# A change to a kernel

A Trainium2 kernel in Tile. Each change is traced through the code before it is run; then its result is given, and at the end why.

## The inputs

From the reference program:

~~~python
D_MODEL = 1024
BATCH = 1
SEQ = 512
DEPTH = 2
HEAD_DIM = 64
A_HEADS = 8
A_KV_HEADS = 2
B_GROUPS = ((128, 1), (512, 4), (2048, 16))
B_HEADS_PER_GROUP = 4
B_HEADS = len(B_GROUPS) * B_HEADS_PER_GROUP
GRID_W = 64
ROPE_THETA = 10000.0
Q_BLOCK = 128
N_EXPERTS = 16
N_GROUPS = 4
EXPERTS_PER_GROUP = N_EXPERTS // N_GROUPS
TOP_K = 2
D_EXPERT = 256
LN_EPS = 1e-5
RMS_EPS = 1e-6
DN_ALPHA = (2.0 * DEPTH) ** 0.25
DN_BETA = (8.0 * DEPTH) ** -0.25
A_Q = A_HEADS * HEAD_DIM
A_KV = A_KV_HEADS * HEAD_DIM
B_W = B_HEADS * HEAD_DIM
B_OUT = B_HEADS_PER_GROUP * HEAD_DIM
N_IN = A_Q + 2 * A_KV + 3 * B_W + 2 * D_MODEL
IN_SPLITS = (A_Q, A_Q + A_KV, A_Q + 2 * A_KV, A_Q + 2 * A_KV + B_W,
             A_Q + 2 * A_KV + 2 * B_W, A_Q + 2 * A_KV + 3 * B_W)
kernel_name = "hybrid_gqa_dilated_moe_encoder"
_drawn_inputs = setup_inputs
def setup_inputs(seed: int = 0) -> dict:
    key = jax.random.key(seed)
    ks = jax.random.split(key, 24)
    f32 = jnp.float32
    n = lambda k, shape, sc: jax.random.normal(k, shape, f32) * sc
    d = D_MODEL
    return {
        "x": n(ks[0], (BATCH, SEQ, d), 1.0),
        "c": n(ks[1], (BATCH, d), 1.0),
        "w_ada": n(ks[2], (DEPTH, d, 6 * d), 0.5 * d ** -0.5),
        "b_ada": n(ks[3], (DEPTH, 6 * d), 0.02),
        "w_in": n(ks[4], (DEPTH, d, N_IN), d ** -0.5),
        "q_norm_g": 1.0 + n(ks[5], (DEPTH, HEAD_DIM), 0.02),
        "k_norm_g": 1.0 + n(ks[6], (DEPTH, HEAD_DIM), 0.02),
        "w_branch_a": n(ks[7], (DEPTH, A_Q, d), A_Q ** -0.5),
        "w_branch_b": n(ks[8], (DEPTH, B_OUT, d), B_OUT ** -0.5),
        "w_out": n(ks[9], (DEPTH, d, d), DN_BETA * d ** -0.5),
        "ln1_g": 1.0 + n(ks[10], (DEPTH, d), 0.02),
        "ln1_b": n(ks[11], (DEPTH, d), 0.02),
        "w_router": n(ks[12], (d, N_EXPERTS), d ** -0.5),
        "router_bias": n(ks[13], (N_EXPERTS,), 0.01),
        "w_exp_gate": n(ks[14], (DEPTH, N_EXPERTS, d, D_EXPERT), d ** -0.5),
        "w_exp_up": n(ks[15], (DEPTH, N_EXPERTS, d, D_EXPERT), d ** -0.5),
        "w_exp_down": n(ks[16], (DEPTH, N_EXPERTS, D_EXPERT, d), DN_BETA * D_EXPERT ** -0.5),
        "ln2_g": 1.0 + n(ks[17], (DEPTH, d), 0.02),
        "ln2_b": n(ks[18], (DEPTH, d), 0.02),
    }
def setup_inputs(seed=0):
    import zlib
    import numpy as np
    out = dict(_drawn_inputs(seed))
    spreads = {}
    factors = {'b_ada': 4.042, 'q_norm_g': 25.739, 'k_norm_g': 25.245, 'router_bias': 3.338}
    for name, (base, spread) in spreads.items():
        noise = np.random.default_rng([zlib.crc32(name.encode()), seed]).standard_normal(out[name].shape)
        drawn = base * np.exp(spread * noise) if base else spread * noise
        out[name] = __import__('jax').numpy.asarray(drawn.astype(out[name].dtype))
    for name, factor in factors.items():
        out[name] = (out[name] * factor).astype(out[name].dtype)
    return out
~~~

## The kernel

This version passes the check below. Parts that the changes do not touch are left out, as marked.

~~~python
from contextlib import ExitStack
import numpy as np
import concourse.bass as bass
import concourse.tile as tile
from concourse import mybir
F32 = mybir.dt.float32
F32R = mybir.dt.float32r
BF16 = mybir.dt.bfloat16
I32 = mybir.dt.int32
AF = mybir.ActivationFunctionType
OP = mybir.AluOpType
X = mybir.AxisListType.X
PSUM = bass.MemoryType.PSUM
DRAM = bass.MemoryType.DRAM
P = 128
S = 512
D = 1024
NT = S // P
DEPTH = 2
HD = 64
NE = 16
NG = 4
CAP = 128
LIM = CAP
ALPHA = float((2.0 * DEPTH) ** 0.25)
LN_EPS = 1e-5
RMS_EPS = 1e-6
FAR = 1.0e6
NEG = -1.0e30
_COLS = {}
def constants():
    parts = []
    off = [0]
    def add(name, a):
        a = np.asarray(a, np.float32).reshape(P, -1)
        _COLS[name] = (off[0], a.shape[1])
        off[0] += a.shape[1]
        parts.append(a)
# ... lines 39 to 42 left out
    row = np.repeat(np.arange(S // 64), 64).astype(np.float32)
    col = np.tile(np.arange(64), S // 64).astype(np.float32)
# ... lines 45 to 51 left out
    slope = np.exp2(-8.0 * np.arange(1, 13) / 12).astype(np.float32)
    def bias(g, dist, valid):
        b = -slope[4 * g:4 * g + 4, None, None] * dist[None].astype(np.float32)
        b = np.where(valid[None], b, np.float32(NEG))
        return b[[0, 2, 1, 3]].transpose(1, 0, 2)
# ... lines 57 to 61 left out
    add("eid", np.tile(np.arange(NE), (P, 1)))
    add("tokv", np.stack([2 * (np.arange(NT)[None, :] * P + p[:, None]) + k for k in range(2)], 1))
    add("enc4", np.tile(4 - np.arange(16) % 4, (P, 1)))
# ... lines 65 to 70 left out
def build(tc, A, out, dbg=None):
    nc = tc.nc
    dbg = dbg or {}
    with ExitStack() as es:
        pool = lambda **k: es.enter_context(tc.tile_pool(**k))
        cst = pool(name="cst", bufs=1)
        wp = pool(name="wp", bufs=2)
        fp = pool(name="fp", bufs=NF4)
        rp = pool(name="rp", bufs=NROW)
        ep = pool(name="ep", bufs=NE8)
        sp = pool(name="sp", bufs=5)
        sm = pool(name="sm", bufs=4)
        ps = pool(name="ps", bufs=1, space=PSUM)
        dr = pool(name="dr", bufs=1, space=DRAM)
        V, ACT, PE, PO, SY = nc.vector, nc.scalar, nc.tensor, nc.gpsimd, nc.sync
        def f4(name, shape, dt=F32):
            return fp.tile([P] + list(shape), dt, tag="f4", name=name)
        def e8(name, shape, dt=F32):
            return ep.tile([P] + list(shape), dt, tag="e8", name=name)
        def sc(name, shape, dt=F32, p=P):
            return sp.tile([p] + list(shape), dt, tag="sc", name=name)
        def small(name, shape, dt=F32, bufs=4, p=P):
            return sm.tile([p] + list(shape), dt, tag=name, name=name, bufs=bufs)
        def pmm(shape, name="mm"):
            return ps.tile(shape, F32, tag="mm", name=name, bufs=2)
        def ptp(shape, name="tp", dt=F32):
            return ps.tile(shape, dt, tag="tp", name=name, bufs=2)
        def pat(shape, name="at"):
            return ps.tile(shape, F32, tag="at", name=name, bufs=4)
        def dump(name, ap, view):
            if name in dbg:
                SY.dma_start(view(dbg[name]), ap)
        csrc = A["consts"]
        ct = {}
        for n in ("ident", "ones", "eid", "tokv", "enc4", "sel", "mhalf"):
            o, w = _COLS[n]
            t = cst.tile([P, w], F32, name="c_" + n)
            ACT.dma_start(t, csrc[:, o:o + w])
            ct[n] = t
        ident, ones = ct["ident"], ct["ones"]
        identr = cst.tile([P, P], F32R, name="identr")
        V.tensor_copy(identr, ident)
        trib = cst.tile([P, P], BF16, name="trib")
        PO.dma_start(trib, csrc[:, _COLS["tri"][0]:_COLS["tri"][0] + P])
        oneb = cst.tile([P, P], BF16, name="oneb")
# ... lines 116 to 119 left out
        tokv = cst.tile([P, 2, NT], I32, name="tokv")
        V.tensor_copy(tokv, ct["tokv"].rearrange("p (k t) -> p k t", k=2))
        farv = cst.tile([P, NE], I32, name="farv")
        V.memset(farv, 1 << 20)
        cond = cst.tile([P, 8], F32, name="cond")
        craw = cst.tile([P, 8], F32, name="craw")
# ... lines 126 to 128 left out
        brows = cst.tile([P, P], F32, name="brows")
        ACT.dma_start(brows[0:96, :], A["b_ada"].rearrange("l (c n) -> (l c) n", n=P))
        wrt = cst.tile([P, 8, NE], F32, name="wrt")
        ACT.dma_start(wrt, A["w_router"].rearrange("(k p) e -> p k e", p=P))
        rbias = cst.tile([P, NE], F32, name="rbias")
        ACT.dma_start(rbias, A["router_bias"][None, :].to_broadcast([P, NE]))
        y2 = dr.tile([2 * S, D], F32, name="y2")
        moddr = {(l, k): dr.tile([1, D], F32, name=f"mod{l}_{k}") for l in range(DEPTH) for k in range(6)}
        xdr = dr.tile([S, D], F32, name="xdr")
        def wraw(src, shape, name="raw"):
            raw = wp.tile([P] + shape, F32, tag="raw", name=name, bufs=NRAW)
            SY.dma_start(raw, src)
            return raw
        def wsplit(src, shape, big=False):
            raw = wraw(src, shape)
            a = shape[0]
            h = a // 2
            hs = []
            if big:
                Hb = e8("wHb", shape, F32R)
                Lb = e8("wLb", shape, F32R)
            for i in range(2):
                s = slice(i * h, (i + 1) * h)
                if big:
                    H, L = Hb[:, s], Lb[:, s]
                else:
                    H = wp.tile([P, h] + shape[1:], F32R, tag="wH", name="wH", bufs=NWH)
                    L = wp.tile([P, h] + shape[1:], F32R, tag="wL", name="wL", bufs=NWH)
                ACT.copy(H, raw[:, s])
                V.tensor_sub(L, raw[:, s], H.bitcast(F32))
                hs.append((H, L))
            return lambda k, c: tuple(z[:, k % h, c] for z in hs[k // h])
        def gemm3(o, ks, lf, rf):
            n = len(ks)
            for i, k in enumerate(ks):
                lH, lL = lf(k)
                rH, rL = rf(k)
                PE.matmul(o, lhsT=lH, rhs=rH, start=(i == 0), stop=False)
                PE.matmul(o, lhsT=lH, rhs=rL, start=False, stop=False)
                PE.matmul(o, lhsT=lL, rhs=rH, start=False, stop=(i == n - 1))
        def row_load(src):
            r = rp.tile([P, D], F32, tag="row", name="row")
            ACT.dma_start(r, src.to_broadcast([P, D]))
            return r
        def ada_acc(l, c):
            acc = sc("acc", [512])
            for h in range(2):
                raw = wraw(A["w_ada"][l, h * 512:(h + 1) * 512, c * 512:(c + 1) * 512]
                           .rearrange("(k p) n -> p k n", p=P), [4, 512], name="araw")
                for k in range(4):
                    ck = cond[:, 4 * h + k:4 * h + k + 1]
                    if h == 0 and k == 0:
                        V.tensor_scalar(acc, raw[:, k, :], ck, None, op0=OP.mult)
                    else:
                        V.scalar_tensor_tensor(acc, raw[:, k, :], ck, acc, op0=OP.mult, op1=OP.add)
            return acc
        def ada_sum(l, c, m):
            acc = ada_acc(l, c)
            p = pmm([P, 512], "adap")
            PE.matmul(p[0:m, :], lhsT=ones[:, 0:m], rhs=acc, start=True, stop=False)
            for i in range(4):
                j = 48 * l + 4 * c + i
                PE.matmul(p[0:m, i * P:(i + 1) * P], lhsT=ident[0:96, j:j + 1].to_broadcast([96, m]), rhs=brows[0:96, :],
                          start=False, stop=(i == 3))
            return p
        def ada_now(l, kind):
            r = rp.tile([P, D], F32, tag="row", name="row")
            for i in range(2):
                p = ada_sum(l, 2 * kind + i, P)
                if kind in (1, 4):
                    V.tensor_scalar(r[:, i * 512:(i + 1) * 512], p, 1.0, None, op0=OP.add)
                else:
                    V.tensor_copy(r[:, i * 512:(i + 1) * 512], p)
            return r
        def ada_later(l, kind, i):
            p = ada_sum(l, 2 * kind + i, 1)
            r = sc("adar", [512])
            if kind in (1, 4):
                V.tensor_scalar(r[0:1, :], p[0:1, :], 1.0, None, op0=OP.add)
            else:
                V.tensor_copy(r[0:1, :], p[0:1, :])
            PO.dma_start(moddr[l, kind][:, i * 512:(i + 1) * 512], r[0:1, :])
        def pool_rsqrt(name, src, eps, mult, n):
            r = small(name, [n])
            PO.tensor_scalar(r, src, mult, eps, op0=OP.mult, op1=OP.add)
            PO.tensor_tensor(r, r, mhalf[:, :n], op=OP.pow)
            return r
        def norm(src, name, g, b):
            st = small("st", [2, 6])
            for i in range(2):
                V.bn_stats(st[:, i, :], src[:, i * 512:(i + 1) * 512])
            mv = small("mv", [2])
            V.bn_aggr(mv, st.rearrange("p a b -> p (a b)"))
            r = pool_rsqrt("rstd", mv[:, 1:2], LN_EPS, 1.0, 1)
            n = f4(name, [D])
            V.scalar_tensor_tensor(n, src, mv[:, 0:1], g, op0=OP.subtract, op1=OP.mult)
            V.scalar_tensor_tensor(n, n, r, b, op0=OP.mult, op1=OP.add)
            return n
        def transposes(src, dst, n, w=P):
            for i in range(n):
                PE.transpose(dst[:, i, :], src(i), ident)
        def split_ps(p, H, L):
            ACT.copy(H, p)
            V.tensor_sub(L, p, H.bitcast(F32))
        def tcols(t):
            return slice(t * P, (t + 1) * P)
        def layer(l, xt):
# ... lines 236 to 252 left out
            def hcol(k, s):
                return hH[k // 2][:, k % 2, s], hL[k // 2][:, k % 2, s]
            def wblk(c):
                return wsplit(w_in[:, c:c + 256].rearrange("(k p) n -> p k n", p=P), [8, 256])
# ... lines 257 to 276 left out
            for b in range(3):
                W = wblk(256 * b)
                for t in range(NT):
                    p = pmm([P, 256])
                    gemm3(p, range(8), lambda k: hcol(k, tcols(t)), lambda k: W(k, slice(0, 256)))
                    if b < 2:
                        ACT.copy(qk[t][:, 256 * b:256 * b + 256], p)
                    else:
                        ACT.copy(qk[t][:, 512:640], p[:, 0:128])
                        ACT.copy(vA[:, t, :], p[:, 128:256])
            todo = [(l, k, i) for k in (2, 3, 4, 5) for i in range(2)]
            if l + 1 < DEPTH:
                todo += [(l + 1, k, i) for k in (1, 0) for i in range(2)]
            def ada_step():
                if todo:
                    ada_later(*todo.pop(0))
            qB, kB, vB = [], [], []
            def perm(ap, g, b):
                if g == 0:
                    return ap[..., tcols(b)]
                return ap.rearrange("p (t c) -> p c t", c=4)[:, b, :]
            def fill_b():
                for g in range(3):
                    qkb = e8("qkB", [4, S])
                    for which, lst in ((0, qB), (1, kB)):
                        W = wblk(768 + 768 * which + 256 * g)
                        dst = qkb[:, 2 * which:2 * which + 2, :]
                        for c in range(2):
                            p = pmm([P, S])
                            gemm3(p, range(8), lambda k: W(k, slice(c * P, (c + 1) * P)),
                                  lambda k: hcol(k, slice(0, S)))
# ... lines 308 to 311 left out
                    W = wblk(2304 + 256 * g)
# ... lines 313 to 330 left out
            def fill_g():
                for j in range(4):
                    dst = e8("gate", [4, S])
                    for b in range(2):
                        W = wblk(3072 + 512 * j + 256 * b)
                        for c in range(2):
                            p = pmm([P, S])
                            gemm3(p, range(8), lambda k: W(k, slice(c * P, (c + 1) * P)), lambda k: hcol(k, slice(0, S)))
                            ACT.copy(dst[:, 2 * b + c, :], p)
                            yield
                        ada_step()
                    gates.append(dst)
            fillb, fillg = fill_b(), fill_g()
            def step(f, n=1):
                for _ in range(n):
                    next(f, None)
# ... lines 347 to 394 left out
            PR, AV = {}, {}
# ... lines 396 to 409 left out
            def a_trans(h, t):
                if t == 0:
                    AV[h] = [rp.tile([P, 2, S], F32, tag="row", name=f"pT{i}") for i in range(2)]
                pT = AV[h]
                pp = PR.pop((h, t))
                p = ptp([P, 4, P])
                transposes(lambda i: pp[:, i * P:(i + 1) * P], p, 4)
                ACT.copy(pT[0][:, :, tcols(t)], p[:, 0:2, :])
                V.tensor_copy(pT[1][:, :, tcols(t)], p[:, 2:4, :])
            def a_out(h):
                kv = h // 4
                pT = AV.pop(h)
                o = 64 * (h % 2)
                if h % 2 == 0:
                    AV["p"] = pat([P, S], "av")
                av = AV["p"]
                for kt in range(NT):
                    PE.matmul(av[o:o + 64, :], lhsT=vA[:, kt, kv * HD:(kv + 1) * HD], rhs=pT[kt // 2][:, kt % 2, :],
                              start=(kt == 0), stop=(kt == NT - 1))
                if h % 2 == 1:
                    ACT.copy(aT[h // 4][:, (h // 2) % 2, :], av)
            units = [(h, t) for h in range(8) for t in range(NT)]
            LAG = 2
# ... lines 433 to 442 left out
            for i in range(4):
                dump(f"aT{l}", aT[i // 2][:, i % 2, :], lambda a: a[i * P:(i + 1) * P])
            step(fillb, 100)
            biasB = []
            for g, w in ((0, 1024), (1, 1024)):
                o = _COLS[f"bias{g}"][0]
                bt = rp.tile([P, w], F32, tag="row", name="biasB")
                ACT.dma_start(bt, csrc[:, o:o + w])
                for q in range(g + 1):
                    biasB.append(bt[:, q * 512:(1024 if g == 0 else q * 512 + 512)].rearrange("p (i k) -> p i k", i=4))
            nmB = small("nmB", [3, NT, 4], bufs=1)
            dB = small("dB", [3, NT, 4], bufs=1)
            oB = []
            for g in range(3):
                oacc = [pat([P, S], f"ob{i}") for i in range(2)]
                for b in range(NT):
                    if g == 0:
                        lo, hi = max(0, P * b - 64), min(S, P * b + 192)
                        w = hi - lo
                        j0 = lo - (P * b - 64)
                    for u in range(2):
                        step(fillg)
                        hs = (u, u + 2)
                        o = 64 * u
                        wid = w if g == 0 else P
                        s = pat([P, 2, 256], "sB")
                        for ii in range(2):
                            lq = perm(qB[g][o:o + 64, ii, :], g, b)
                            rk = kB[g][o:o + 64, ii, lo:hi] if g == 0 else perm(kB[g][o:o + 64, ii, :], g, b)
                            PE.matmul(s[:, ii, 0:wid], lhsT=lq, rhs=rk, start=True, stop=True)
                        z = sc("zB", [2, wid])
                        bs = biasB[g][:, 2 * u:2 * u + 2, j0:j0 + wid] if g == 0 else biasB[g][:, 2 * u:2 * u + 2, :]
                        V.tensor_add(z, s[:, :, 0:wid], bs)
                        V.tensor_reduce(nmB[:, g, b, 2 * u:2 * u + 2], z, axis=X, op=OP.max, negate=True)
                        for ii in range(2):
                            j = 2 * u + ii
                            ACT.activation(z[:, ii, :], z[:, ii, :], AF.Exp, bias=nmB[:, g, b, j:j + 1],
                                           accum_out=dB[:, g, b, j:j + 1])
                        if g == 0:
                            segs = []
                            for sidx in (b, b + 1):
                                slo, shi = max(0, P * sidx - 64), min(S, P * sidx + 64)
                                segs.append((sidx, slo - lo, shi - slo))
                        else:
                            segs = [(b, 0, P)]
                        ns = len(segs)
                        p = ptp([P, 2, ns, P])
                        for ii in range(2):
                            for si, (sidx, c0, cw) in enumerate(segs):
                                PE.transpose(p[0:cw, ii, si, :], z[:, ii, c0:c0 + cw], ident)
                        pT = sc("pTB", [2, ns, P])
                        if all(cw == P for _, _, cw in segs):
                            ACT.copy(pT, p)
                        else:
                            for si, (sidx, c0, cw) in enumerate(segs):
                                ACT.copy(pT[0:cw, :, si, :], p[0:cw, :, si, :])
                        for ii, i in enumerate(hs):
                            for si, (sidx, c0, cw) in enumerate(segs):
                                vt = vB[g][0][0:cw, sidx, i * HD:(i + 1) * HD] if sidx < 4 else vB[g][1][0:cw, i * HD:(i + 1) * HD]
                                PE.matmul(oacc[ii][o:o + 64, tcols(b)], lhsT=vt, rhs=pT[0:cw, ii, si, :],
                                          start=(si == 0), stop=(si == ns - 1))
                ob = f4("oB", [2, S])
                for i in range(2):
                    if g == 0:
                        ACT.copy(ob[:, i, :], oacc[i])
                    else:
                        ACT.copy(ob[:, i, :].rearrange("p (t c) -> p c t", c=4), oacc[i].rearrange("p (c t) -> p c t", c=4))
                oB.append(ob)
            st4 = [[f4(f"st{i}{j}", [2, S])[0:4] for j in range(2)] for i in range(2)]
            rows = [[st4[i][0][:, 0, :], st4[i][0][:, 1, :], st4[i][1][:, 0, :]] for i in range(2)]
            for src, dst in ((nmB, rows[0]), (dB, rows[1])):
                for g in range(3):
                    p = ptp([P, S])
                    for b in range(NT):
                        PE.transpose(perm(p[0:4, :], g, b), src[:, g, b, :], ident)
                    ACT.copy(dst[g], p[0:4, :])
            nM, zt = st4[0][1][:, 1, :], st4[1][1][:, 1, :]
            V.tensor_tensor(nM, rows[0][0], rows[0][1], op=OP.min)
            V.tensor_tensor(nM, nM, rows[0][2], op=OP.min)
            for g in range(3):
                PO.tensor_tensor(rows[0][g], nM, rows[0][g], op=OP.subtract)
                ACT.activation(rows[0][g], rows[0][g], AF.Exp)
                PO.tensor_tensor(rows[1][g], rows[1][g], rows[0][g], op=OP.mult)
            PO.tensor_tensor(zt, rows[1][0], rows[1][1], op=OP.add)
            PO.tensor_tensor(zt, zt, rows[1][2], op=OP.add)
            V.reciprocal(zt, zt)
            for g in range(3):
                PO.tensor_tensor(rows[0][g], rows[0][g], zt, op=OP.mult)
            bH = f4("bH", [2, S], F32R)
            bL = f4("bL", [2, S], F32R)
            for i in range(2):
                for g in range(3):
                    p = pat([P, S], "fb")
                    PE.matmul(p, lhsT=selv[0:4, i, :], rhs=rows[0][g], start=True, stop=True)
                    V.tensor_mul(oB[g][:, i, :], oB[g][:, i, :], p)
                PO.tensor_tensor(oB[0][:, i, :], oB[0][:, i, :], oB[1][:, i, :], op=OP.add)
                V.tensor_add(oB[0][:, i, :], oB[0][:, i, :], oB[2][:, i, :])
                dump(f"bT{l}", oB[0][:, i, :], lambda a: a[i * P:(i + 1) * P])
                ACT.copy(bH[:, i, :], oB[0][:, i, :])
                V.tensor_sub(bL[:, i, :], oB[0][:, i, :], bH[:, i, :].bitcast(F32))
            aH = [f4(f"aH{i}", [2, S], F32R) for i in range(2)]
            aL = [f4(f"aL{i}", [2, S], F32R) for i in range(2)]
            for i in range(2):
                ACT.copy(aH[i], aT[i])
                V.tensor_sub(aL[i], aT[i], aH[i].bitcast(F32))
            step(fillg, 100)
            for j in (0, 2, 1, 3):
                for b in range(2):
                    ACT.activation(gates[j][:, 2 * b:2 * b + 2], gates[j][:, 2 * b:2 * b + 2], AF.Sigmoid)
            mH = [f4(f"mH{i}", [2, S], F32R) for i in range(4)]
            mL = [f4(f"mL{i}", [2, S], F32R) for i in range(4)]
            wa = A["w_branch_a"][l]
            wb = A["w_branch_b"][l]
            WB = None
            for b in range(2):
                WA = wsplit(wa[:, 512 * b:512 * b + 512].rearrange("(k p) n -> p k n", p=P), [4, 512])
                WB = wsplit(wb[:, 512 * b:512 * b + 512].rearrange("(k p) n -> p k n", p=P), [2, 512])
                for c in range(4):
                    cc = slice(c * P, (c + 1) * P)
                    ch = 4 * b + c
                    pa = pmm([P, S])
                    gemm3(pa, range(4), lambda k: WA(k, cc),
                          lambda k: (aH[k // 2][:, k % 2, :], aL[k // 2][:, k % 2, :]))
                    pb = pmm([P, S])
                    gemm3(pb, range(2), lambda k: WB(k, cc),
                          lambda k: (bH[:, k, :], bL[:, k, :]))
                    ga = gates[ch // 4][:, ch % 4, :]
                    gb = gates[2 + ch // 4][:, ch % 4, :]
                    V.tensor_mul(ga, pa, ga)
                    V.tensor_mul(gb, pb, gb)
                    PO.tensor_tensor(ga, ga, gb, op=OP.add)
                    dump(f"mT{l}", ga, lambda a: a[ch * P:(ch + 1) * P])
                    Hm, Lm = mH[ch // 2][:, ch % 2, :], mL[ch // 2][:, ch % 2, :]
                    ACT.copy(Hm, ga)
                    V.tensor_sub(Lm, ga, Hm.bitcast(F32))
            r_g1 = row_load(moddr[l, 2])
            r_g = row_load(A["ln1_g"][l:l + 1, :])
            r_b = row_load(A["ln1_b"][l:l + 1, :])
            xr = []
            for t in range(NT):
                z = f4(f"xr{t}", [D])
                ACT.dma_start(z, (A["x"][0] if l == 0 else xdr)[tcols(t), :])
                ACT.mul(z, z, ALPHA)
                xr.append(z)
            WO = [wsplit(A["w_out"][l][:, 256 * b:256 * b + 256].rearrange("(k p) n -> p k n", p=P), [8, 256], big=(b >= 2))
                  for b in range(4)]
            r_sc2 = row_load(moddr[l, 4])
            r_sh2 = row_load(moddr[l, 3])
            lg = pat([P, NT, NE], "lg")
            h2d = dr.tile([S, D], F32, name=f"h2d{l}")
            x1 = []
            for t in range(NT):
                for b in range(4):
                    cb = slice(256 * b, 256 * b + 256)
                    p = pmm([P, 256])
                    gemm3(p, range(8), lambda k: (mH[k // 2][:, k % 2, tcols(t)], mL[k // 2][:, k % 2, tcols(t)]),
                          lambda k: WO[b](k, slice(0, 256)))
                    y = sc("mix", [256])
                    V.tensor_mul(y, p, r_g1[:, cb])
                    V.tensor_add(xr[t][:, cb], xr[t][:, cb], y)
                n = norm(xr[t], "x1", r_g, r_b)
                dump(f"x1_{l}", n, lambda a: a[tcols(t)])
                x1.append(n)
                n2 = norm(n, "h2", r_sc2, r_sh2)
                dump(f"h2_{l}", n2, lambda a: a[tcols(t)])
                SY.dma_start(h2d[tcols(t), :], n2)
                ACT.mul(n, n, ALPHA)
                hT = f4("h2T", [8, P])
                for q in range(2):
                    p = ptp([P, 4, P])
                    transposes(lambda i: n2[:, (4 * q + i) * P:(4 * q + i + 1) * P], p, 4)
                    ACT.copy(hT[:, 4 * q:4 * q + 4, :], p)
                for k in range(8):
                    PE.matmul(lg[:, t, :], lhsT=hT[:, k, :], rhs=wrt[:, k, :], start=(k == 0), stop=(k == 7))
# ... lines 617 to 621 left out
            NTG = NT * NG
# ... lines 623 to 625 left out
            def first_max(src, n, tag):
                m = rt(tag + "m", [n])
                V.reduce_max(m, src, axis=X)
                e = rt(tag + "e", [n, 4])
                bc = lambda z: z[:, :, None].to_broadcast([P, n, 4])
                V.tensor_tensor(e, src, bc(m), op=OP.is_equal)
                ev = enc4.rearrange("p (a e) -> p a e", e=4)[:, 0:1, :].to_broadcast([P, n, 4])
                V.tensor_mul(e, e, ev)
                r = rt(tag + "r", [n])
                V.reduce_max(r, e, axis=X)
                V.tensor_tensor(e, ev, bc(r), op=OP.is_equal)
                return m, e
# ... lines 638 to 689 left out
            sdr = dr.tile([CAP * NE, 1], I32, name=f"slots{l}")
# ... lines 691 to 708 left out
            with tc.If(rv > LIM):
# ... lines 710 to 716 left out
                with tc.For_i(0, NE, 1) as e:
                    fg = wp.tile([P, 8, 256], F32, tag="raw", name="fg", bufs=NRAW)
                    SY.dma_start(fg, A["w_exp_gate"][l][bass.ds(e, 1)].rearrange("o (k p) n -> p (o k) n", p=P))
                    fu = wp.tile([P, 8, 256], F32, tag="raw", name="fu", bufs=NRAW)
                    SY.dma_start(fu, A["w_exp_up"][l][bass.ds(e, 1)].rearrange("o (k p) n -> p (o k) n", p=P))
                    fd = wp.tile([P, 2, D], F32, tag="raw", name="fd", bufs=NRAW)
                    SY.dma_start(fd, A["w_exp_down"][l][bass.ds(e, 1)].rearrange("o (k p) n -> p (o k) n", p=P))
                    for t in range(NT):
# ... lines 725 to 741 left out
                        transposes(lambda i: a[:, i * P:(i + 1) * P], p, 2)
                        aT2 = sc("faT", [2, P])
                        V.tensor_copy(aT2, p)
                        for j in range(2):
                            js = slice(512 * j, 512 * j + 512)
                            py = pmm([P, 512])
                            for k in range(2):
                                PE.matmul(py, lhsT=aT2[:, k, :], rhs=fd[:, k, js], start=(k == 0), stop=(k == 1))
                            yt = sc("fy", [512])
                            V.tensor_mul(yt, py, r_g2[:, js])
                            V.tensor_add(x1[t][:, js], x1[t][:, js], yt)
# ... lines 753 to 755 left out
            y_ins = []
            XE, XS, WD = {}, {}, {}
            def x_load(e):
                xe = f4("xe", [D])
                PO.memset(xe, 0.0)
                PO.indirect_dma_start(
                    out=xe, out_offset=None, in_=h2d,
                    in_offset=bass.IndirectOffsetOnAxis(ap=tidx[:, e:e + 1], axis=0),
                    bounds_check=S - 1, oob_is_err=False)
                XE[e] = xe
            def x_split(e):
                xe = XE.pop(e)
                xH = f4("xH", [8, P], F32R)
                xL = f4("xL", [8, P], F32R)
                for q in range(2):
                    p = ptp([P, 4, P])
                    transposes(lambda i: xe[:, (4 * q + i) * P:(4 * q + i + 1) * P], p, 4)
                    split_ps(p, xH[:, 4 * q:4 * q + 4, :], xL[:, 4 * q:4 * q + 4, :])
                XS[e] = xH, xL
            def x_up(e):
                xH, xL = XS.pop(e)
                pp = []
                for w in ("w_exp_gate", "w_exp_up"):
                    W = wsplit(A[w][l, e].rearrange("(k p) n -> p k n", p=P), [8, 256])
# ... lines 780 to 785 left out
                W = wsplit(A["w_exp_down"][l, e].rearrange("(k p) n -> p k n", p=P), [2, D], big=True)
# ... lines 787 to 821 left out
            for t in range(NT):
# ... lines 823 to 831 left out
                if l + 1 < DEPTH:
                    SY.dma_start(xdr[tcols(t), :], n)
                else:
                    SY.dma_start(out[0][tcols(t), :], n)
                xo.append(n)
            return xo
        xt = []
        for t in range(NT):
            z = f4(f"x{t}", [D])
            ACT.dma_start(z, A["x"][0][tcols(t), :])
            xt.append(z)
        for l in range(DEPTH):
            xt = layer(l, xt)
NF4 = 17
NE8 = 5
NROW = 5
NRAW = 3
NWH = 4
_INS = ["x", "c", "w_ada", "b_ada", "w_in", "q_norm_g", "k_norm_g", "w_branch_a", "w_branch_b", "w_out",
        "ln1_g", "ln1_b", "w_router", "router_bias", "w_exp_gate", "w_exp_up", "w_exp_down", "ln2_g", "ln2_b"]
def kernel(**inputs):
    import concourse.bacc as bacc
    from concourse.bass_utils import run_bass_kernel_spmd
    nc = bacc.Bacc("TRN2", target_bir_lowering=False, num_devices=1)
    arrays, A = {}, {}
    for name in _INS:
        a = np.ascontiguousarray(inputs[name])
        arrays[f"in_{name}"] = a
        A[name] = nc.dram_tensor(f"in_{name}", a.shape, mybir.dt.from_np(a.dtype), kind="ExternalInput").ap()
    a = constants()
    arrays["in_consts"] = a
    A["consts"] = nc.dram_tensor("in_consts", a.shape, F32, kind="ExternalInput").ap()
    out = nc.dram_tensor("out_0", (1, S, D), F32, kind="ExternalOutput").ap()
    with tile.TileContext(nc) as tc:
        build(tc, A, out)
    r = run_bass_kernel_spmd(nc, [arrays], core_ids=[0])
    return r.results[0]["out_0"]
~~~

## The check

Each version is built for the chip and then run in the instruction-level simulator with its race detector on. The run must end, and the outputs must be finite and agree with the reference within bounds. A version can fail by a data race, a semaphore race, a deadlock, NaN or inf, wrong values, a read of memory that it has not written, or a refusal by the build. The simulator fills memory that was never written with NaN and refuses most reads of bytes that still belong to an earlier tile. Tile gives a tile its slot at its first write; tiles of one tag take their slots in the order in which the code first writes them, while other ready work may be reordered; a deadlock over slots is found when the kernel is built.

## Change 1, to the kernel above

~~~diff
--- before.py
+++ after.py
@@ -142,12 +142,13 @@
         def wsplit(src, shape, big=False):
             raw = wraw(src, shape)
             a = shape[0]
-            h = a // 2
+            h = 512 // shape[1] if shape[1] < 512 else 1
             hs = []
             if big:
+                h = a // 2
                 Hb = e8("wHb", shape, F32R)
                 Lb = e8("wLb", shape, F32R)
-            for i in range(2):
+            for i in range(a // h):
                 s = slice(i * h, (i + 1) * h)
                 if big:
                     H, L = Hb[:, s], Lb[:, s]
@@ -171,43 +172,48 @@
             ACT.dma_start(r, src.to_broadcast([P, D]))
             return r
         def ada_acc(l, c):
-            acc = sc("acc", [512])
-            for h in range(2):
-                raw = wraw(A["w_ada"][l, h * 512:(h + 1) * 512, c * 512:(c + 1) * 512]
-                           .rearrange("(k p) n -> p k n", p=P), [4, 512], name="araw")
-                for k in range(4):
-                    ck = cond[:, 4 * h + k:4 * h + k + 1]
+            acc = sp.tile([P, 512], F32, tag="acc", name="acc", bufs=2)
+            for h in range(4):
+                raw = wp.tile([P, 2, 512], F32, tag="araw", name="araw", bufs=NARAW)
+                SY.dma_start(raw, A["w_ada"][l, h * 256:(h + 1) * 256, c * 512:(c + 1) * 512]
+                             .rearrange("(k p) n -> p k n", p=P))
+                for k in range(2):
+                    ck = cond[:, 2 * h + k:2 * h + k + 1]
                     if h == 0 and k == 0:
                         V.tensor_scalar(acc, raw[:, k, :], ck, None, op0=OP.mult)
                     else:
                         V.scalar_tensor_tensor(acc, raw[:, k, :], ck, acc, op0=OP.mult, op1=OP.add)
             return acc
-        def ada_sum(l, c, m):
-            acc = ada_acc(l, c)
-            p = pmm([P, 512], "adap")
-            PE.matmul(p[0:m, :], lhsT=ones[:, 0:m], rhs=acc, start=True, stop=False)
+        def ada_bias(p, l, c, m):
             for i in range(4):
                 j = 48 * l + 4 * c + i
                 PE.matmul(p[0:m, i * P:(i + 1) * P], lhsT=ident[0:96, j:j + 1].to_broadcast([96, m]), rhs=brows[0:96, :],
                           start=False, stop=(i == 3))
+        def ada_put(l, c, p):
+            r = sc("adar", [512])
+            V.tensor_scalar(r[0:1, :], p[0:1, :], 1.0 if c // 2 in (1, 4) else 0.0, None, op0=OP.add)
+            PO.dma_start(moddr[l, c // 2][:, (c % 2) * 512:(c % 2) * 512 + 512], r[0:1, :])
+        def ada_sum(l, c, acc, m):
+            p = pmm([P, 512], "adap")
+            PE.matmul(p[0:m, :], lhsT=ones[:, 0:m], rhs=acc, start=True, stop=False)
+            ada_bias(p, l, c, m)
             return p
         def ada_now(l, kind):
             r = rp.tile([P, D], F32, tag="row", name="row")
             for i in range(2):
-                p = ada_sum(l, 2 * kind + i, P)
-                if kind in (1, 4):
-                    V.tensor_scalar(r[:, i * 512:(i + 1) * 512], p, 1.0, None, op0=OP.add)
-                else:
-                    V.tensor_copy(r[:, i * 512:(i + 1) * 512], p)
+                p = ada_sum(l, 2 * kind + i, ada_acc(l, 2 * kind + i), P)
+                V.tensor_scalar(r[:, i * 512:(i + 1) * 512], p, 1.0 if kind in (1, 4) else 0.0, None, op0=OP.add)
             return r
-        def ada_later(l, kind, i):
-            p = ada_sum(l, 2 * kind + i, 1)
-            r = sc("adar", [512])
-            if kind in (1, 4):
-                V.tensor_scalar(r[0:1, :], p[0:1, :], 1.0, None, op0=OP.add)
-            else:
-                V.tensor_copy(r[0:1, :], p[0:1, :])
-            PO.dma_start(moddr[l, kind][:, i * 512:(i + 1) * 512], r[0:1, :])
+        def ada_pe(l, c):
+            p = pmm([P, 512], "adap")
+            for h in range(2):
+                raw = wraw(A["w_ada"][l, h * 512:(h + 1) * 512, c * 512:(c + 1) * 512]
+                           .rearrange("(k p) n -> p k n", p=P), [4, 512], name="praw")
+                for k in range(4):
+                    PE.matmul(p[0:1, :], lhsT=cond[:, 4 * h + k:4 * h + k + 1], rhs=raw[:, k, :],
+                              start=(h == 0 and k == 0), stop=False)
+            ada_bias(p, l, c, 1)
+            ada_put(l, c, p)
         def pool_rsqrt(name, src, eps, mult, n):
             r = small(name, [n])
             PO.tensor_scalar(r, src, mult, eps, op0=OP.mult, op1=OP.add)
@@ -284,12 +290,15 @@
                     else:
                         ACT.copy(qk[t][:, 512:640], p[:, 0:128])
                         ACT.copy(vA[:, t, :], p[:, 128:256])
-            todo = [(l, k, i) for k in (2, 3, 4, 5) for i in range(2)]
-            if l + 1 < DEPTH:
-                todo += [(l + 1, k, i) for k in (1, 0) for i in range(2)]
+            todo = list(ADA[l])
+            done = []
             def ada_step():
+                acc = ada_acc(l, todo[0]) if todo else None
+                if done:
+                    c, prev = done.pop()
+                    ada_put(l, c, ada_sum(l, c, prev, 1))
                 if todo:
-                    ada_later(*todo.pop(0))
+                    done.append((todo.pop(0), acc))
             qB, kB, vB = [], [], []
             def perm(ap, g, b):
                 if g == 0:
@@ -453,62 +462,78 @@
             nmB = small("nmB", [3, NT, 4], bufs=1)
             dB = small("dB", [3, NT, 4], bufs=1)
             oB = []
-            for g in range(3):
-                oacc = [pat([P, S], f"ob{i}") for i in range(2)]
-                for b in range(NT):
-                    if g == 0:
-                        lo, hi = max(0, P * b - 64), min(S, P * b + 192)
-                        w = hi - lo
-                        j0 = lo - (P * b - 64)
-                    for u in range(2):
-                        step(fillg)
-                        hs = (u, u + 2)
-                        o = 64 * u
-                        wid = w if g == 0 else P
-                        s = pat([P, 2, 256], "sB")
-                        for ii in range(2):
-                            lq = perm(qB[g][o:o + 64, ii, :], g, b)
-                            rk = kB[g][o:o + 64, ii, lo:hi] if g == 0 else perm(kB[g][o:o + 64, ii, :], g, b)
-                            PE.matmul(s[:, ii, 0:wid], lhsT=lq, rhs=rk, start=True, stop=True)
-                        z = sc("zB", [2, wid])
-                        bs = biasB[g][:, 2 * u:2 * u + 2, j0:j0 + wid] if g == 0 else biasB[g][:, 2 * u:2 * u + 2, :]
-                        V.tensor_add(z, s[:, :, 0:wid], bs)
-                        V.tensor_reduce(nmB[:, g, b, 2 * u:2 * u + 2], z, axis=X, op=OP.max, negate=True)
-                        for ii in range(2):
-                            j = 2 * u + ii
-                            ACT.activation(z[:, ii, :], z[:, ii, :], AF.Exp, bias=nmB[:, g, b, j:j + 1],
-                                           accum_out=dB[:, g, b, j:j + 1])
+            PB, OB = {}, {}
+            def b_segs(g, b):
+                if g:
+                    return [(b, 0, P)]
+                lo = max(0, P * b - 64)
+                r = []
+                for z in (b, b + 1):
+                    a0, a1 = max(0, P * z - 64), min(S, P * z + 64)
+                    r.append((z, a0 - lo, a1 - a0))
+                return r
+            def b_scores(g, b, u):
+                o = 64 * u
+                if g == 0:
+                    lo, hi = max(0, P * b - 64), min(S, P * b + 192)
+                    wid, j0 = hi - lo, lo - (P * b - 64)
+                else:
+                    wid, j0 = P, 0
+                s = pat([P, 2, 256], "sB")
+                for ii in range(2):
+                    lq = perm(qB[g][o:o + 64, ii, :], g, b)
+                    rk = kB[g][o:o + 64, ii, lo:hi] if g == 0 else perm(kB[g][o:o + 64, ii, :], g, b)
+                    PE.matmul(s[:, ii, 0:wid], lhsT=lq, rhs=rk, start=True, stop=True)
+                z = sc("zB", [2, wid])
+                V.tensor_add(z, s[:, :, 0:wid], biasB[g][:, 2 * u:2 * u + 2, j0:j0 + wid])
+                V.tensor_reduce(nmB[:, g, b, 2 * u:2 * u + 2], z, axis=X, op=OP.max, negate=True)
+                for ii in range(2):
+                    j = 2 * u + ii
+                    ACT.activation(z[:, ii, :], z[:, ii, :], AF.Exp, bias=nmB[:, g, b, j:j + 1],
+                                   accum_out=dB[:, g, b, j:j + 1])
+                PB[g, b, u] = z
+            def b_out(g, b, u):
+                z = PB.pop((g, b, u))
+                segs = b_segs(g, b)
+                ns = len(segs)
+                o = 64 * u
+                if b == 0 and u == 0:
+                    OB[g] = [pat([P, S], f"ob{i}") for i in range(2)]
+                p = ptp([P, 2, ns, P])
+                for ii in range(2):
+                    for si, (sidx, c0, cw) in enumerate(segs):
+                        PE.transpose(p[0:cw, ii, si, :], z[:, ii, c0:c0 + cw], ident)
+                pT = sc("pTB", [2, ns, P])
+                if all(cw == P for _, _, cw in segs):
+                    ACT.copy(pT, p)
+                else:
+                    for si, (sidx, c0, cw) in enumerate(segs):
+                        ACT.copy(pT[0:cw, :, si, :], p[0:cw, :, si, :])
+                for ii in range(2):
+                    i = u + 2 * ii
+                    for si, (sidx, c0, cw) in enumerate(segs):
+                        vt = vB[g][0][0:cw, sidx, i * HD:(i + 1) * HD] if sidx < 4 else vB[g][1][0:cw, i * HD:(i + 1) * HD]
+                        PE.matmul(OB[g][ii][o:o + 64, tcols(b)], lhsT=vt, rhs=pT[0:cw, ii, si, :],
+                                  start=(si == 0), stop=(si == ns - 1))
+                if b == NT - 1 and u == 1:
+                    ob = f4("oB", [2, S])
+                    for i in range(2):
                         if g == 0:
-                            segs = []
-                            for sidx in (b, b + 1):
-                                slo, shi = max(0, P * sidx - 64), min(S, P * sidx + 64)
-                                segs.append((sidx, slo - lo, shi - slo))
+                            ACT.copy(ob[:, i, :], OB[g][i])
                         else:
-                            segs = [(b, 0, P)]
-                        ns = len(segs)
-                        p = ptp([P, 2, ns, P])
-                        for ii in range(2):
-                            for si, (sidx, c0, cw) in enumerate(segs):
-                                PE.transpose(p[0:cw, ii, si, :], z[:, ii, c0:c0 + cw], ident)
-                        pT = sc("pTB", [2, ns, P])
-                        if all(cw == P for _, _, cw in segs):
-                            ACT.copy(pT, p)
-                        else:
-                            for si, (sidx, c0, cw) in enumerate(segs):
-                                ACT.copy(pT[0:cw, :, si, :], p[0:cw, :, si, :])
-                        for ii, i in enumerate(hs):
-                            for si, (sidx, c0, cw) in enumerate(segs):
-                                vt = vB[g][0][0:cw, sidx, i * HD:(i + 1) * HD] if sidx < 4 else vB[g][1][0:cw, i * HD:(i + 1) * HD]
-                                PE.matmul(oacc[ii][o:o + 64, tcols(b)], lhsT=vt, rhs=pT[0:cw, ii, si, :],
-                                          start=(si == 0), stop=(si == ns - 1))
-                ob = f4("oB", [2, S])
-                for i in range(2):
-                    if g == 0:
-                        ACT.copy(ob[:, i, :], oacc[i])
-                    else:
-                        ACT.copy(ob[:, i, :].rearrange("p (t c) -> p c t", c=4), oacc[i].rearrange("p (c t) -> p c t", c=4))
-                oB.append(ob)
-            st4 = [[f4(f"st{i}{j}", [2, S])[0:4] for j in range(2)] for i in range(2)]
+                            ACT.copy(ob[:, i, :].rearrange("p (t c) -> p c t", c=4),
+                                     OB[g][i].rearrange("p (c t) -> p c t", c=4))
+                    oB.append(ob)
+            units = [(g, b, u) for g in range(3) for b in range(NT) for u in range(2)]
+            LAG = 2
+            for i in range(len(units) + LAG):
+                if i < len(units):
+                    b_scores(*units[i])
+                if i % 2 == 1:
+                    step(fillg)
+                if i >= LAG:
+                    b_out(*units[i - LAG])
+            st4 = [[rp.tile([P, 2, S], F32, tag="row", name=f"st{i}{j}")[0:4] for j in range(2)] for i in range(2)]
             rows = [[st4[i][0][:, 0, :], st4[i][0][:, 1, :], st4[i][1][:, 0, :]] for i in range(2)]
             for src, dst in ((nmB, rows[0]), (dB, rows[1])):
                 for g in range(3):
@@ -528,6 +553,24 @@
             V.reciprocal(zt, zt)
             for g in range(3):
                 PO.tensor_tensor(rows[0][g], rows[0][g], zt, op=OP.mult)
+            aH = [f4(f"aH{i}", [2, S], F32R) for i in range(2)]
+            aL = [f4(f"aL{i}", [2, S], F32R) for i in range(2)]
+            for i in range(2):
+                ACT.copy(aH[i], aT[i])
+                V.tensor_sub(aL[i], aT[i], aH[i].bitcast(F32))
+            step(fillg, 100)
+            for j in (0, 2, 1, 3):
+                for b in range(2):
+                    ACT.activation(gates[j][:, 2 * b:2 * b + 2], gates[j][:, 2 * b:2 * b + 2], AF.Sigmoid)
+            wa = A["w_branch_a"][l]
+            wb = A["w_branch_b"][l]
+            for b in range(2):
+                WA = wsplit(wa[:, 512 * b:512 * b + 512].rearrange("(k p) n -> p k n", p=P), [4, 512])
+                for c in range(4):
+                    p = pmm([P, S])
+                    gemm3(p, range(4), lambda k: WA(k, slice(c * P, (c + 1) * P)),
+                          lambda k: (aH[k // 2][:, k % 2, :], aL[k // 2][:, k % 2, :]))
+                    V.tensor_mul(gates[b][:, c, :], p, gates[b][:, c, :])
             bH = f4("bH", [2, S], F32R)
             bL = f4("bL", [2, S], F32R)
             for i in range(2):
@@ -540,36 +583,16 @@
                 dump(f"bT{l}", oB[0][:, i, :], lambda a: a[i * P:(i + 1) * P])
                 ACT.copy(bH[:, i, :], oB[0][:, i, :])
                 V.tensor_sub(bL[:, i, :], oB[0][:, i, :], bH[:, i, :].bitcast(F32))
-            aH = [f4(f"aH{i}", [2, S], F32R) for i in range(2)]
-            aL = [f4(f"aL{i}", [2, S], F32R) for i in range(2)]
-            for i in range(2):
-                ACT.copy(aH[i], aT[i])
-                V.tensor_sub(aL[i], aT[i], aH[i].bitcast(F32))
-            step(fillg, 100)
-            for j in (0, 2, 1, 3):
-                for b in range(2):
-                    ACT.activation(gates[j][:, 2 * b:2 * b + 2], gates[j][:, 2 * b:2 * b + 2], AF.Sigmoid)
             mH = [f4(f"mH{i}", [2, S], F32R) for i in range(4)]
             mL = [f4(f"mL{i}", [2, S], F32R) for i in range(4)]
-            wa = A["w_branch_a"][l]
-            wb = A["w_branch_b"][l]
-            WB = None
             for b in range(2):
-                WA = wsplit(wa[:, 512 * b:512 * b + 512].rearrange("(k p) n -> p k n", p=P), [4, 512])
                 WB = wsplit(wb[:, 512 * b:512 * b + 512].rearrange("(k p) n -> p k n", p=P), [2, 512])
                 for c in range(4):
-                    cc = slice(c * P, (c + 1) * P)
                     ch = 4 * b + c
-                    pa = pmm([P, S])
-                    gemm3(pa, range(4), lambda k: WA(k, cc),
-                          lambda k: (aH[k // 2][:, k % 2, :], aL[k // 2][:, k % 2, :]))
-                    pb = pmm([P, S])
-                    gemm3(pb, range(2), lambda k: WB(k, cc),
-                          lambda k: (bH[:, k, :], bL[:, k, :]))
-                    ga = gates[ch // 4][:, ch % 4, :]
-                    gb = gates[2 + ch // 4][:, ch % 4, :]
-                    V.tensor_mul(ga, pa, ga)
-                    V.tensor_mul(gb, pb, gb)
+                    p = pmm([P, S])
+                    gemm3(p, range(2), lambda k: WB(k, slice(c * P, (c + 1) * P)), lambda k: (bH[:, k, :], bL[:, k, :]))
+                    ga, gb = gates[b][:, c, :], gates[2 + b][:, c, :]
+                    V.tensor_mul(gb, p, gb)
                     PO.tensor_tensor(ga, ga, gb, op=OP.add)
                     dump(f"mT{l}", ga, lambda a: a[ch * P:(ch + 1) * P])
                     Hm, Lm = mH[ch // 2][:, ch % 2, :], mL[ch // 2][:, ch % 2, :]
@@ -753,6 +776,9 @@
                     sh = small("ovs", [NT, NE], bufs=1)
                     V.tensor_copy(sh[:, :, 0:NE - 1], ovf[:, :, 1:NE])
                     V.tensor_copy(ovf[:, :, 0:NE - 1], sh[:, :, 0:NE - 1])
+            if l + 1 < DEPTH:
+                for c in ADA_GAP:
+                    ada_pe(l + 1, c)
             y_ins = []
             XE, XS, WD = {}, {}, {}
             def x_load(e):
@@ -842,11 +868,14 @@
             xt.append(z)
         for l in range(DEPTH):
             xt = layer(l, xt)
-NF4 = 17
+NF4 = 16
 NE8 = 5
 NROW = 5
 NRAW = 3
-NWH = 4
+NARAW = 2
+ADA_GAP = (2, 3, 0, 1, 4, 5, 8)
+ADA = ((4, 5, 8, 9, 6, 7, 10, 11), (9, 6, 7, 10, 11))
+NWH = 6
 _INS = ["x", "c", "w_ada", "b_ada", "w_in", "q_norm_g", "k_norm_g", "w_branch_a", "w_branch_b", "w_out",
         "ln1_g", "ln1_b", "w_router", "router_bias", "w_exp_gate", "w_exp_up", "w_exp_down", "ln2_g", "ln2_b"]
 def kernel(**inputs):
~~~

### Trace

1. Hunks in order.
   - `wsplit`: the non-big chunk height `h` changes, and the loop becomes `a // h`. Tags `wH`/`wL`.
   - `ada_acc`: `acc` gets its own tag (2 slots). Raw weights move to tag `araw`, four [2,512] pieces.
   - `ada_bias`, `ada_put`, `ada_sum`, `ada_now`, `ada_pe`: the adaLN sum is split up. `ada_pe` does it on the tensor engine from tag `raw`, into PSUM tag `mm`.
   - `todo`/`done`: chunk ids come from `ADA[l]`, and the sum lags one call behind its accumulation.
   - Branch B: scores and outputs are pipelined with LAG 2; tags `at`, `tp`, `sc`. `st4` moves from `f4` to `row`.
   - aH/aL, sigmoids and the branch A product move ahead of the fusion.
   - `ADA_GAP` calls come before the experts.
   - Constants: NF4 17 to 16, NARAW 2, NWH 4 to 6.

2. Space. `wH` and `wL` were 4 slots of [4,256] fp32 (4096 B) each: 2 × 4 × 4096 = 32768 B. Now every non-big chunk holds 512 elements (2048 B): 2 × 6 × 2048 = 24576 B, so 8192 B less. `f4` loses one 4096 B slot. `acc` adds 2 × 2048 = 4096 B and `araw` adds 2 × 4096 = 8192 B. The net change is 0 B, and the passing kernel fitted.

3. Chunk shapes in `wsplit`. For [8,256], `512 // 256` gives h = 2 and four chunks. For [4,512], h = 1 and four chunks. For [2,512], h = 1 and two chunks. With `big`, h returns to `a // 2`, giving 4 for [8,256] and 1 for [2,D], two chunks each. The returned lambda uses `k // h` and `k % h`: with h = 2, k = 0, 3, 7 give chunks 0, 1, 3 and rows 0, 1, 1. The indices are right.

4. Do six `wH` slots cover every set held at once? One `wblk` needs four, used and released before the next is finished, with two left for prefetch. The branch A `WA` needs four and `WB` two, in separate loops now. That leaves the place that keeps several splits together:
   `WO = [wsplit(A["w_out"][l][:, 256 * b:256 * b + 256]..., [8, 256], big=(b >= 2)) for b in range(4)]`.
   WO[2] and WO[3] are big and take four of five `e8` slots. WO[0] and WO[1] are not big, so they take 4 + 4 = 8 `wH` tiles and 8 `wL` tiles. Before the change each took two, 2 + 2 = 4, exactly the old NWH = 4. Now eight are asked of six.

5. Can the two missing slots come free early? The readers are `for t in range(NT): for b in range(4):` with `WO[b](k, slice(0, 256))`. WO[0] chunk 0 (k = 0, 1) is read at t = 0, 1, 2 and 3, so its release follows the t = 3, b = 0 matmuls. WO[1] chunks 0 and 1 take slots five and six. WO[1] chunk 2 (k = 4, 5) needs a slot of WO[0], and so waits for t = 3. The group t = 0, b = 1 needs chunk 2 at k = 4. In program order that is a cycle: t = 0, b = 1 waits on chunk 2, which waits on t = 3, b = 0, which comes later.

6. Could reordering of ready work break the cycle? The outputs use `pmm`, tag `mm`, two slots, first written in code order. The group t = 0, b = 1 starts at k = 0..3 and keeps its slot, since k = 4 is never ready. The other slot can serve t = 0, b = 2, then b = 3, then t = 1, b = 0. Next, t = 1, b = 1 takes it and also sticks at k = 4. Both `mm` slots are then held, so t = 2 and t = 3 never begin, and WO[0] chunk 0 is never released. No order of the ready work gets past this. The slot search at build time meets it in layer 0.

7. adaLN rows: each piece h covers rows h·256 to h·256 + 255 with `cond` column 2h + k; h = 0, 1, 3 give columns 0–1, 2–3, 6–7, the old pairing. `ada_pe` uses columns 4h + k with [128,1] fp32 weights and writes partition 0 only. Its first matmul starts the group and `ada_bias` ends it, adding into the same bank. Both the PSUM target and the SBUF operands are legal for TensorE.

8. Is the last lagged chunk ever put? `fill_g` calls `ada_step` once per j and b or once per j; the remaining calls are in left-out lines. The old layer 0 drained twelve entries, so at least twelve calls were needed there, against eight chunks plus one drain now. For layer 1, `ADA_GAP` gives chunks 2, 3, 0, 1, 4, 5, 8 and `ADA[1]` gives 9, 6, 7, 10, 11, and together with no repeats these are all twelve. The old layer 1 list had eight entries, so nothing printed leaves chunk 11 unput.

9. Branch B pipeline. At trip i = 2, z for units 0, 1, 2 are live, plus `pTB` and perhaps `adar`: five, equal to the five `sc` slots, and `adar` ends with its own DMA. At the group change, i = 10, the score tile for unit 10 is written before OB[1], and the two OB[0] tiles are copied out at i = 9 (unit 7). The four `at` slots suffice. Per the Trainium skill's PSUM page, an opening matmul clears bits over the whole bank in the quadrants written; the column groups at different b close before the next opens on the same quadrants, and data stays.

10. `st4` takes four of five `row` slots once the two `biasB` rows have had their last read; no `row` tile is asked for until `r_g1`, after the fusion. For `f4` around the mix: mH and mL 8, xr 4, x1, h2 and h2T 3 give 15 at t = 0, within 16. `gates[ch // 4]` equals `gates[b]`, and `gates[2 + b]` likewise, so the split products keep their indices.

11. Weighing. Space is unchanged and the indices hold, so no refusal over space and no wrong value precedes. The one fault found is eight simultaneously needed `wH` (and `wL`) tiles against six slots, certain on every schedule by steps 5 and 6. The forecast is a deadlock over slots, reported while the kernel is built, in layer 0's output projection.

Verdict before the run: it deadlocks (chance of passing: 4 in 100).

### Result

The version deadlocked.

~~~text
DeadlockException: Deadlock detected!
Tile acc_8659 (needed by I-8662, InstTensorScalarPtr from kernel.py::183) is waiting for a slot of tag 'acc' (without tag= or offset=, a tile's tag is its name) of pool 'sp' (bufs=2); all of that tag's slots are held by acc_8279, acc_8423.
Tile araw_8668 (needed by I-8669, InstDMACopy from kernel.py::178) is waiting for a slot of tag 'araw' (without tag= or offset=, a tile's tag is its name) of pool 'wp' (bufs=2); all of that tag's slots are held by araw_8660, araw_8664.
Tile row_4770 (needed by I-4771, InstDMACopy from kernel.py::172) is waiting for a slot of tag 'row' (without tag= or offset=, a tile's tag is its name) of pool 'rp' (bufs=5); all of that tag's slots are held by row_3943, row_3945, row_3947, row_4013, row_4015.
Tile wH_3989 (needed by I-3991, InstTensorCopy from kernel.py::158) is waiting for a slot of tag 'wH' (without tag= or offset=, a tile's tag is its name) of pool 'wp' (bufs=6); all of that tag's slots are held by wH_3963, wH_3967, wH_3971, wH_3975, wH_3981, wH_3985.
Tile mm_4103 (needed by I-4104, InstMatmult from kernel.py::167) is waiting for a slot of tag 'mm' (without tag= or offset=, a tile's tag is its name) of pool 'ps' (bufs=2); all of that tag's slots are held by mm_4047, mm_4075.
If the tiles on a line above must be live at the same time, raise bufs= for their tag or give some of them another tag.
  line 894, in kernel: with tile.TileContext(nc) as tc:
~~~

## Trying a fix

Steps 4 and 5 found it: `wH_3989` is WO[1]'s third chunk; `wH_3963` to `wH_3975` are WO[0], `wH_3981` and `wH_3985` WO[1]. `mm_4047`, `mm_4075` and waiting `mm_4103` are t = 0, b = 1 to 3. WO[0] must be finished before t = 0, b = 1; interchanging loops needs no space.

~~~diff
--- before.py
+++ after.py
@@ -615,6 +615,6 @@
             h2d = dr.tile([S, D], F32, name=f"h2d{l}")
             x1 = []
-            for t in range(NT):
-                for b in range(4):
+            for b in range(4):
+                for t in range(NT):
                     cb = slice(256 * b, 256 * b + 256)
                     p = pmm([P, 256])
@@ -624,4 +624,5 @@
                     V.tensor_mul(y, p, r_g1[:, cb])
                     V.tensor_add(xr[t][:, cb], xr[t][:, cb], y)
+            for t in range(NT):
                 n = norm(xr[t], "x1", r_g, r_b)
                 dump(f"x1_{l}", n, lambda a: a[tcols(t)])
~~~

The four b = 0 groups use only WO[0], whose slots then go to WO[1] chunks 2 and 3 before b = 1 needs them. Space, sums and constants stay as they are. The f4 peak cannot rise: xr holds four tiles as before, and mH and mL end before the first norm. The remaining risk is a second fault behind this one, in the left-out expert lines, in layer 1 with sixteen f4 slots, or in the moved adaLN sums. Chance of passing: 82 in 100.

The patched version passed the check.

The run confirms that interchanging the loops cures the fault, with all six slots and the chunking kept; it was not run on a chip. It gives up overlap: the t = 0 `norm` now follows every b = 0 to 2 product. Blocks b = 1 to 3 did not need the new order. "WO[0] must be finished before t = 0, b = 1" is too strong: only its chunks 0 and 1 need their last reads done, before that group reads WO[1] chunks 2 and 3. "mH and mL end before the first norm" holds in code order only: the t = 0 `norm` needs no product of another t, so it may run while the b = 3 products of t = 1 to 3 still read mH and mL. Those 8 tiles, xr's 4 and the 3 of x1, h2 and h2T are 15, within 16.

## Why change 1 failed

The rule, from the message: a tile waits while its tag's slots are all held, so for each chunk that still waits, the last read of some chunk that holds a slot has to be able to come before the waiting chunk's first read. In the first kernel the same loop order was safe because `h = a // 2` made two chunks per split, and the two splits without `big` together filled exactly `NWH = 4`.

On a chip. The build stops while the instructions are being ordered, so no program exists and nothing reaches a chip.

The trace in hindsight. Steps 4 and 5 decided it, and the run bears them out.

Step 6 is false in its detail: "The other slot can serve t = 0, b = 2, then b = 3, then t = 1, b = 0." The b = 2 block holds its `mm` slot as well, and b = 3 never gets one. The `mix` tile of b = 2 shares tag `sc` with that of b = 1, and tiles of one tag are first written in code order, so the b = 2 output cannot be read out before the stuck b = 1 block. That puts t = 3 out of reach even sooner, so the step's conclusion stands.

Step 8 rested on left-out lines for the remaining `ada_step` calls. The patched version settles that doubt, and the space and slot doubts of steps 2 and 9 and of the `row` tiles in step 10, since it leaves those lines unchanged and passes.

To carry over. When a change cuts a weight split into more chunks, recount that tag's tiles over every place that builds several splits before the first is used up. Then check, in the order of the reading loop, whether each chunk still waiting for a slot can have one from a chunk whose last read comes before the waiting chunk's first read.
